# Transformer block: sparse attention, convolution branch, and gated FFN by Strassen products

A Trainium2 kernel in Tile, and a series of changes to it. Each change is traced through the code, then its result is given.

The kernel computes one transformer block for 1024 tokens of width 1024, with the fp32 operands of most of its weight products split into a high and a low F32R part and three matmuls per product. The FFN up projection runs over 22 chunks of 128 channels; per chunk seven products, `P1` to `P7`, accumulate in PSUM tiles of tags `B1`, `B2` and `B3`, and `slot(c, k)` interleaves them with the next chunk's weight preparation and the previous chunk's convolution taps. The taps write `a_d` and `g_d` in DRAM, from which `hidden` and `down` form the FFN output two chunks at a time. Every tile has a tag with a fixed number of slots, taken at its first write and released after its last reader, and semaphores follow the data dependencies. Inside the `tc.manual_schedule` blocks the tensor, scalar, vector and gpsimd engines run in written order; outside them ready work may be reordered.

## The inputs

The reference program's inputs, by name, type and shape:

~~~text
x: float32 [1, 1024, 1024]
p: float32 [1, 1, 1024, 256]
positions: int32 [1, 1024]
norm_mix_g: float32 [1, 1024]
w_in: float32 [1, 1024, 4376]
pe_k: float32 [1, 32, 64]
pe_v: float32 [1, 32, 64]
cmp_k_w1: float32 [1, 2048, 128]
cmp_k_w2: float32 [1, 128, 64]
cmp_v_w1: float32 [1, 2048, 128]
cmp_v_w2: float32 [1, 128, 64]
conv_dw_w: float32 [1, 31, 1, 512]
conv_dw_b: float32 [1, 512]
conv_ln_g: float32 [1, 512]
conv_ln_b: float32 [1, 512]
w_a: float32 [1, 512, 1024]
w_b: float32 [1, 512, 1024]
w_o: float32 [1, 1024, 1024]
norm_ffn_g: float32 [1, 1024]
w_up: float32 [1, 1024, 5632]
ffn_dw_w: float32 [1, 3, 1, 5632]
ffn_dw_b: float32 [1, 5632]
w_down: float32 [1, 2816, 1024]
norm_ple_g: float32 [1, 1024]
w_ple_gate: float32 [1, 1024, 1024]
w_ple_proj: float32 [1, 256, 1024]
norm_final_g: float32 [1024]
~~~

## The kernel

This version passes the check below. Parts that the changes do not touch are left out, as marked.

~~~python
from contextlib import ExitStack
import numpy as np
import concourse.bass as bass
import concourse.tile as tile
from concourse import mybir
from concourse._compat import with_exitstack
F32 = mybir.dt.float32
F32R = mybir.dt.float32r
BF16 = mybir.dt.bfloat16
I32 = mybir.dt.int32
AF = mybir.ActivationFunctionType
OP = mybir.AluOpType
AX = mybir.AxisListType
P = 128
T = 1024
D = 1024
KD = D // P
NCH = T // P
FFN = 2816
NF = FFN // P
CONV_CH = 512
CONV_W = 31
NEG = -1e30
EPS = 1e-6
N_CMP = 63
FG = 2
NGA = 4
C_Q, C_KC, C_VC, C_SEL, C_WIN, C_GLU, C_GA, C_GB = 0, 512, 640, 768, 1024, 1304, 2328, 3352
O_GMIX, O_GFFN, O_GPLE, O_GFIN = 0, 8, 16, 24
O_CW = 32
O_CB = O_CW + 4 * CONV_W
O_LG = O_CB + 4
O_LB = O_LG + 4
O_FW = O_LB + 4
O_FB = O_FW + 44 * 3
O_PEK = O_FB + 44
O_PEV = O_PEK + 16
N_PAR = O_PEV + 16
INV_FREQ = [float(np.float32(500000.0) ** (-np.float32(i) / np.float32(16))) for i in range(0, 16, 2)]
MAGIC = 12582912.0
TWO_PI = 2.0 * float(np.pi)
# ... lines 42 to 45 left out
def block_kernel(ctx, tc, xT, pT, pos, par_d, w_in, ck1, ck2, cv1, cv2, w_a, w_b, w_o, w_up, w_down,
                 w_pg, w_pp, outT):
    nc = tc.nc
    sb = ctx.enter_context(tc.tile_pool(name="sb", bufs=1))
    dr = ctx.enter_context(tc.tile_pool(name="dr", bufs=1, space=bass.MemoryType.DRAM))
    BUFS = {"sums": 3, "nm": 4, "rr": 3, "H": 4, "M": 4}
    count = [0]
    pools, where = {}, {}
    def open_pool(name, side=None, **bufs):
        pool = tc.tile_pool(name=name, bufs=1, side=side, reuse_waits="tile")
        pools[name] = pool, pool.__enter__(), bufs
        where.update({tag: pools[name][1] for tag in bufs})
        BUFS.update(bufs)
    def close_pool(*names):
        for name in names:
            pool, tiles, bufs = pools.pop(name)
            pool.__exit__(None, None, None)
            for tag in [tag for tag in bufs if where[tag] is tiles]:
                del where[tag]
    def t(tag, shape, dt=F32):
        count[0] += 1
        return where.get(tag, sb).tile(shape, dt, name=f"{tag}_{count[0]}", tag=tag, bufs=BUFS.get(tag, 1))
# ... lines 68 to 72 left out
    PB = {}
    psum = [None, None]
    def psum_banks(**banks):
        if psum[0] is not None:
            psum[0].__exit__(None, None, None)
        psum[0] = tc.tile_pool(name="ps", bufs=1, space=bass.MemoryType.PSUM, reuse_waits="tile")
        psum[1] = psum[0].__enter__()
        PB.clear()
        PB.update(banks)
    def ps(tag, shape):
        count[0] += 1
        return psum[1].tile(shape, F32, name=f"ps{tag}_{count[0]}", tag="ps" + tag, bufs=PB[tag])
    conv_ps = tc.tile_pool(name="conv_ps", bufs=1, space=bass.MemoryType.PSUM, reuse_waits="tile")
    conv_banks = conv_ps.__enter__()
    psum_banks(A=2, PT=1, F=1)
    def f(ap):
        return ap.bitcast(F32)
    HALF = [slice(0, 512), slice(512, 1024)]
    def split_w(raw, shape, hi_tag="wh", lo_tag="wl", eng=nc.gpsimd):
        hi = t(hi_tag, shape, F32R)
        lo = t(lo_tag, shape, F32R)
        nc.scalar.activation(hi, raw, AF.Copy)
        eng.tensor_tensor(lo, raw, f(hi), op=OP.subtract)
        return hi, lo
    def load_w(src, shape, hi_tag="wh", lo_tag="wl", raw_tag="raw", eng=nc.gpsimd):
        raw = t(raw_tag, shape)
        nc.sync.dma_start(raw, src)
        return split_w(raw, shape, hi_tag, lo_tag, eng)
    def mm3(out, lh, ll, rh, rl, start, stop):
        nc.tensor.matmul(out, lh, rh, start=start, stop=False)
        nc.tensor.matmul(out, lh, rl, start=False, stop=False)
        return nc.tensor.matmul(out, ll, rh, start=False, stop=stop)
    def product(pz, w, xh, xl, o=0):
        n = len(xh)
        for k in range(n):
            hi, lo = w[0][:, k, o:o + P], w[1][:, k, o:o + P]
            for s in HALF:
                nc.tensor.matmul(pz[:, s], hi, xh[k][:, s], start=k == 0, stop=False)
                nc.tensor.matmul(pz[:, s], hi, xl[k][:, s], start=False, stop=False)
            for s in HALF:
                nc.tensor.matmul(pz[:, s], lo, xh[k][:, s], start=False, stop=k == n - 1)
    def wcols(w, c0, n, k0=0, k1=KD):
        return w[k0 * P:k1 * P, c0:c0 + n].rearrange("(k p) c -> p k c", p=P)
    par = sb.tile([P, N_PAR], F32, name="par")
    nc.sync.dma_start(par, par_d)
    ident = sb.tile([P, P], F32, name="ident")
# ... lines 119 to 121 left out
    ones = sb.tile([P, 1], F32, name="ones")
    nc.vector.memset(ones, 1.0)
    Rs = t("Rs", [P, T])
    rT = sb.tile([P, NCH], F32, name="rT")
    rTs = sb.tile([P, NCH], F32, name="rTs")
    mhalf = sb.tile([P, NCH], F32, name="mhalf")
# ... lines 128 to 142 left out
    def rstd(sq, *tags):
        return rstd_part([sq[0]], 0, 4, *tags) + rstd_part([sq[1]], 4, 4, *tags)
    def queued_after(*marks):
        st = ExitStack()
        for m in marks:
            st.enter_context(tc.issue_after(m.ins))
        return st
    def split_gain(j, src, goff, uh, ul):
        g = par[:, goff + j:goff + j + 1]
        hi = nc.scalar.activation(uh, src, AF.Copy, scale=g)
        return hi, nc.vector.scalar_tensor_tensor(ul, src, g, f(uh), op0=OP.mult, op1=OP.subtract)
    def add_sq_half(j, src, sq, hf, eng):
        if j == 0:
            nc.scalar.activation(sq[hf], src[:, HALF[hf]], AF.Square)
        else:
            s = t("PW", [P, 512])
            nc.scalar.activation(s, src[:, HALF[hf]], AF.Square)
            eng.tensor_tensor(sq[hf], sq[hf], s, op=OP.add)
    def new_sq():
        return [t("PW", [P, 512]) for _ in range(2)]
    def add_sq(j, src, sq, *engs):
        for hf in range(2):
            add_sq_half(j, src, sq, hf, engs[hf % len(engs)])
# ... lines 166 to 186 left out
    rTh = sb.tile([P, NCH], F32, name="rTh")
    nc.vector.tensor_scalar(rTh, rT, 0.5, None, op0=OP.mult)
    scr = t("Q", [P, T])
    msk = sb.tile([P, 6, P], BF16, name="msk")
# ... lines 191 to 201 left out
    cmask = sb.tile([P, 120], BF16, name="cmask")
    nc.vector.tensor_copy(cmask, cms)
    valid = sb.tile([P, 1], F32, name="valid")
# ... lines 205 to 207 left out
    NP = NCH + 1
    posi = sb.tile([P, NP], I32, name="posi")
# ... lines 210 to 213 left out
    posf = sb.tile([P, NP], F32, name="posf")
# ... lines 215 to 219 left out
    cosT = sb.tile([P, NP, 8], F32, name="cosT")
    sinT = sb.tile([P, NP, 8], F32, name="sinT")
# ... lines 222 to 229 left out
    PIF = 3.1415925
# ... lines 231 to 241 left out
        def vw(a):
            a = a[:shape[0], :n]
            if len(shape) == 4:
                return a.rearrange("p (a b c) -> p a b c", b=shape[2], c=shape[3])
            if len(shape) == 3:
                return a.rearrange("p (a b) -> p a b", b=shape[2])
            return a
# ... lines 249 to 258 left out
    def z_tile(*w):
        pz = ps("A", [P, T])
        product(pz, w, uh, ul)
        return pz
    pending = []
    def bg(n):
        for _ in range(min(n, len(pending))):
            pending.pop(0)()
# ... lines 267 to 270 left out
    def conv(j, y):
        a = conv_banks.tile([P, T], F32, name=f"conv_{j}", tag="conv", bufs=1)
        nc.vector.tensor_scalar(a, y, cw[:, j, CONV_W - 1:CONV_W], par[:, O_CB + j:O_CB + j + 1], op0=OP.mult, op1=OP.add)
        for s in range(1, CONV_W):
            w = cw[:, j, CONV_W - 1 - s:CONV_W - s]
            nc.vector.scalar_tensor_tensor(a[:, s:], y[:, :T - s], w, a[:, s:], op0=OP.mult, op1=OP.add)
        acc[j] = t("H", [P, T])
        nc.scalar.activation(acc[j], a, AF.Copy)
# ... lines 279 to 289 left out
    W1 = (("k", ck1, "V", O_PEK), ("v", cv1, "K", O_PEV))
    def times_r(dst, pz, early):
        if early:
            nc.scalar.activation(dst, pz, AF.Copy)
            nc.vector.tensor_tensor(dst, dst, Rs, op=OP.mult)
        else:
            nc.vector.tensor_tensor(dst, pz, Rs, op=OP.mult)
# ... lines 297 to 312 left out
    c_d = dr.tile([CONV_CH, T], F32, name="c_d")
# ... lines 314 to 348 left out
    ga_d = dr.tile([D, T], F32, name="ga_d")
    gb_d = dr.tile([D, T], F32, name="gb_d")
    kcmp = sb.tile([P, 2, 64], F32R, name="kcmp")
    vcmp = sb.tile([64, 2, P], F32R, name="vcmp")
# ... lines 353 to 369 left out
            def mv(x):
                return x[:, :, j:j + 8 * (N_CMP - 1) + 1:8].rearrange("p g n -> p n g")
# ... lines 372 to 429 left out
    gates = sb.tile([P, NCH, 24], F32, name="gates")
# ... lines 431 to 475 left out
    q_d = dr.tile([2, T, 256], F32, name="q_d")
    for g in range(2):
        def evac_q(c, pz, g=g):
            z = t("PW", [P, 4, 64])
            nc.scalar.activation(z, pz, AF.Copy, scale=rTs[:, c:c + 1])
            rope(z[:, :, 0:16], cosT[:, c, None, :].to_broadcast([P, 4, 8]),
                 sinT[:, c, None, :].to_broadcast([P, 4, 8]), [P, 4, 8])
            nc.sync.dma_start(q_d[g, c * P:(c + 1) * P, :], z)
# ... lines 484 to 495 left out
    def later(n, fn):
        delayed.setdefault(clock[0] + n, []).append(fn)
    def tick():
        for fn in delayed.pop(clock[0], []):
            fn()
        clock[0] += 1
# ... lines 502 to 506 left out
        def c_load():
            j = len(crs)
            cr = t("M" if j % 2 else "raw", [P, T])
            nc.sync.dma_start(cr, c_d[j * P:(j + 1) * P, :])
            crs.append(cr)
        ch, cl = [], []
        def c_split():
            j = len(ch)
            hi, lo = t("U1", [P, T], F32R), t("U1", [P, T], F32R)
            ch.append(hi)
            cl.append(lo)
            if j + 2 < 4:
                c_load()
            def split(cr=crs[j]):
                nc.scalar.activation(hi, cr, AF.Copy, scale=0.5)
                nc.vector.scalar_tensor_tensor(lo, cr, 0.5, f(hi), op0=OP.mult, op1=OP.subtract)
            later(0, split)
# ... lines 524 to 543 left out
                def out(j=j, s=s, pz=pz, dst=dst):
                    g_t = t("M", [P, 512])
                    nc.vector.tensor_tensor(g_t, pz, Rs[:, s], op=OP.mult)
                    def out2():
                        nc.scalar.activation(g_t, g_t, AF.Tanh, scale=0.5)
                        nc.sync.dma_start(dst[j * P:(j + 1) * P, s], g_t)
                    later(1, out2)
# ... lines 551 to 574 left out
    def blocks_of(br, c):
        lo = 0 if br == "sel" or c < 4 else c - 4
        return list(range(lo, c + 1))
# ... lines 578 to 588 left out
    def q_load(c, g):
        qr = t("M", [P, 4, 2, 64])
        qv = q_d[g, c * P:(c + 1) * P, :].rearrange("p (h d) -> p h d", d=64)
        for a in range(2):
            nc.sync.dma_start(qr[:, :, a, :], qv)
        Qs[c, g] = qr
    def q_prep(c, g):
        qr = Qs[c, g]
        pq = ps("PT", [P, 4, P])
        for h in range(4):
            nc.tensor.transpose(pq[:, h, :], qr[:, h].rearrange("p a d -> p (a d)"), ident)
        Q = Qs[c, g] = t("Q", [P, 4, 2, P], F32R)
        nc.scalar.activation(Q[:, :, 0, :], pq, AF.Copy)
        nc.vector.tensor_tensor(Q[:, :, 1, :], pq, f(Q[:, :, 0, :]), op=OP.subtract)
    def score_steps(c, g, pair):
        steps = []
        for b, br in ((1, "sel"), (2, "win")):
            runs = runs_of(br, c)
            W = len(blocks_of(br, c)) * P
            st = {}
            def step(a, r, br=br, b=b, runs=runs, W=W, st=st):
                Q, K = Qs[c, g], kst[br, g]
                h = 2 * pair + a
                if r == 0:
                    if a == 0:
                        st["sums"] = t("sums", [P, 2])
                    st["p"] = probs[c, g, br, h] = t("PS", [P, T]) if br == "sel" else t("PW", [P, 640])
                    st["nm"] = t("nm", [P, 2])
                p, nm, sums = st["p"], st["nm"], st["sums"]
                i0, n, o, m0 = runs[r]
                pS = ps("S", [P, 512])
                for v in range(2):
                    nc.tensor.matmul(pS[:, :n * P], Q[:, h, v, :], K[:, i0 * P:(i0 + n) * P], start=v == 0,
                                     stop=v == 1)
                nc.vector.tensor_tensor_reduce(out=p[:, o:o + n * P], in0=pS[:, :n * P],
                                               in1=mrow[:, m0 * P:(m0 + n) * P], scale=-1.0,
                                               scalar=nm[:, 0:1] if r else 3e38, op0=OP.add, op1=OP.min,
                                               accum_out=nm[:, r:r + 1])
                if r + 1 < len(runs):
                    return
                def ex():
                    nc.scalar.activation(p[:, :W], p[:, :W], AF.Exp, bias=nm[:, r:r + 1], scale=-1.0,
                                         accum_out=sums[:, a:a + 1])
                later(1, ex)
                if a == 1:
                    def norm():
                        rr = t("rr", [P, 2])
                        nc.vector.reciprocal(rr, sums)
                        for x in range(2):
                            y = probs[c, g, br, 2 * pair + x]
                            i = b * 8 + g * 4 + 2 * pair + x
                            nc.gpsimd.tensor_scalar(y[:, :W], y[:, :W], rr[:, x:x + 1], gates[:, c, i:i + 1],
                                                    op0=OP.mult, op1=OP.mult)
                    later(2, norm)
            for a in range(2):
                for r in range(len(runs)):
                    steps.append(lambda a=a, r=r, step=step: step(a, r))
        return steps
    def cmp_scores(c, g):
        Q = Qs[c, g]
# ... lines 649 to 657 left out
        nc.gpsimd.tensor_tensor(p, p, nm[:, :, None].to_broadcast([P, 4, 64]), op=OP.subtract)
        def b1():
            nc.scalar.activation(p, p, AF.Exp)
        def b2():
            nc.vector.tensor_reduce(sums, p, AX.X, OP.add)
            rr = t("rrc", [P, 4])
            nc.vector.reciprocal(rr, sums)
            for h in range(4):
                nc.gpsimd.tensor_scalar(p[:, h, :], p[:, h, :], rr[:, h:h + 1],
                                        gates[:, c, g * 4 + h:g * 4 + h + 1], op0=OP.mult, op1=OP.mult)
        later(1, b1)
        later(2, b2)
    def cmp_out(c, g):
# ... lines 671 to 674 left out
        pt = t("PT", [P, 2, 4, P], F32R)
        nc.scalar.activation(pt[0:64, 0], pT_[0:64], AF.Copy)
        nc.vector.tensor_tensor(pt[0:64, 1], pT_[0:64], f(pt[0:64, 0]), op=OP.subtract)
        def pv():
            pO = pOs[c, g] = ps("O", [P, 4, P])
            for a in range(2):
                nc.tensor.matmul(pO, vcmp[:, g, :], pt[0:64, a], start=a == 0, stop=False, skip_group_check=True)
        later(1, pv)
    def out_steps(c, g, pair):
        todo = [(br, i, kb) for br in ("sel", "win") for i, kb in enumerate(blocks_of(br, c))]
        cols = slice(2 * pair, 2 * pair + 2)
        def step(n):
            two = todo[n:n + 2]
            m = len(two)
            last = n + 2 >= len(todo)
            pT_ = ps("PT", [P, 2, 2, P])
            for x, (br, i, kb) in enumerate(two):
                for a in range(2):
                    nc.tensor.transpose(pT_[:, x, a, :], probs[c, g, br, 2 * pair + a][:, i * P:(i + 1) * P], ident)
            pt = t("PT", [P, 2, 2, 2, P], F32R)
            nc.scalar.activation(pt[:, 0, :m], pT_[:, :m], AF.Copy)
            def rest():
                nc.vector.tensor_tensor(pt[:, 1, :m], pT_[:, :m], f(pt[:, 0, :m]), op=OP.subtract)
            def pv():
                pO = pOs[c, g]
                for x, (br, i, kb) in enumerate(two):
                    for a in range(2):
                        nc.tensor.matmul(pO[:, cols], vst[br, kb // 4][:, kb % 4, g, :], pt[:, a, x], start=False,
                                         stop=last and x == m - 1 and a == 1, skip_group_check=True)
                if last and pair == 1:
                    later(1, lambda: flush(c, g))
            later(1, pv)
            return rest
        return [lambda n=n: step(n) for n in range(0, len(todo), 2)]
    def flush(c, g):
        pO = pOs[c, g]
        tm = t("M", [64, 4, P])
        nc.scalar.activation(tm, pO[64:P], AF.Copy)
        def add():
            for par_ in range(2):
                for hh in range(2):
                    h = 2 * hh + par_
                    nc.vector.tensor_tensor(oT[2 * g + hh][par_ * 64:(par_ + 1) * 64, c * P:(c + 1) * P],
                                            pO[0:64, h, :], tm[:, h, :], op=OP.add)
        later(1, add)
    with tc.manual_schedule(engines={nc.tensor.engine, nc.scalar.engine, nc.vector.engine, nc.gpsimd.engine}):
# ... lines 721 to 728 left out
        for i in range(-1, len(jobs)):
# ... lines 730 to 735 left out
            for s in range(n):
# ... lines 737 to 740 left out
                if 0 <= k < len(outs):
                    rest = outs[k]()
                if rest is not None:
                    rest()
                if s < len(sc):
# ... lines 746 to 761 left out
    def half_k(j, xh, xl, w):
        pz = ps("A", [P, T])
        product(pz, w, xh, xl, (j % 2) * P)
        return pz
    oh, ol = [], []
    for k in range(4):
        hi, lo = t("K", [P, T], F32R), t("M" if k < 2 else "V", [P, T], F32R)
        nc.scalar.activation(hi, oT[k], AF.Copy)
        nc.vector.tensor_tensor(lo, oT[k], f(hi), op=OP.subtract)
        oh.append(hi)
        ol.append(lo)
    mtags = ["PS"] * 4 + ["Q"] * 2 + ["PT"] * 2 + ["U1"] * 8
    mh, ml = [], []
    first_wo = []
    for j in range(KD):
        if j % 2 == 0:
            w = load_w(wcols(w_a, j * P, 256, 0, 4), [P, 4, 256])
        if j == KD - 2:
            first_wo.append(load_w(wcols(w_o, 0, P), [P, KD, P]))
        pz = half_k(j, oh, ol, w)
        if j == KD - 1:
            first_wo.append(load_w(wcols(w_o, P, P), [P, KD, P]))
        g_t = t("M", [P, T])
        nc.sync.dma_start(g_t, ga_d[j * P:(j + 1) * P, :])
        nc.vector.scalar_tensor_tensor(g_t, g_t, 1.0, pz, op0=OP.add, op1=OP.mult)
        nc.gpsimd.tensor_tensor(g_t, g_t, tb[j], op=OP.add)
        hi, lo = t(mtags[2 * j], [P, T], F32R), t(mtags[2 * j + 1], [P, T], F32R)
        nc.scalar.activation(hi, g_t, AF.Copy, scale=0.5)
        nc.vector.scalar_tensor_tensor(lo, g_t, 0.5, f(hi), op0=OP.mult, op1=OP.subtract)
        mh.append(hi)
        ml.append(lo)
    close_pool("a2", "a3", "a4")
    open_pool("bw", "right", r0=2, A11=1, A12=1)
    open_pool("x1", "right", B11=4, B21=4)
    open_pool("a2", "right", K=4)
    psum_banks(A=2, R=1, Q=1, X=2)
    h_d = dr.tile([D, T], F32, name="h_d")
    pp_d = dr.tile([D, T], F32, name="pp_d")
    a_d = dr.tile([FFN, T], F32, name="a_d")
    g_d = dr.tile([FFN, T], F32, name="g_d")
    N1, N2 = HALF
    ops = {}
    def op_hi(name, src):
        o = t(name, [P, 2, 512], F32R)
        nc.scalar.activation(o[:, 0, :], src, AF.Copy)
        return o
    def op_lo(o, src, eng=nc.vector):
        return eng.tensor_tensor(o[:, 1, :], src, f(o[:, 0, :]), op=OP.subtract)
    def x_op(name, src):
        o = op_hi(name, src)
        op_lo(o, src)
        ops.setdefault(name, []).append(o)
    def normed(j, s, pr):
        g = par[:, O_GFFN + j:O_GFFN + j + 1]
        nc.vector.scalar_tensor_tensor(xs[j][:, s], xs[j][:, s], g, pr, op0=OP.mult, op1=OP.mult)
    def rs_sum(sqs, c0):
        pt = ps("X", [P, 4])
        for c in range(4):
            for i, sq in enumerate(sqs):
                nc.tensor.matmul(pt[:, c:c + 1], sq[:, c * P:(c + 1) * P], ones, start=i == 0, stop=i + 1 == len(sqs))
        nc.vector.tensor_scalar(rT[:, c0:c0 + 4], pt, 1.0 / D, EPS, op0=OP.mult, op1=OP.add)
        nc.gpsimd.tensor_tensor(rT[:, c0:c0 + 4], rT[:, c0:c0 + 4], mhalf[:, c0:c0 + 4], op=OP.pow)
    def rs_row(c0):
        pr = ps("R", [P, 512])
        for c in range(4):
            nc.tensor.matmul(pr[:, c * P:(c + 1) * P], rT[:, c0 + c:c0 + c + 1].to_broadcast([P, P]), ident,
                             start=True, stop=True)
        return pr
    rw, W, sraw = {}, {}, {}
    def up_raw(c):
        rw[c] = t(f"r{c % 2}", [P, KD, P]), t(f"r{c % 2}", [P, KD, P])
        nc.sync.dma_start(rw[c][0], wcols(w_up, c * P, P))
        nc.sync.dma_start(rw[c][1], wcols(w_up, (NF + c) * P, P))
        fa, fg = [r.rearrange("p k c -> p (k c)") for r in rw[c]]
        rw[c] = {"A11": fa[:, N1], "A12": fa[:, N2], "A21": fg[:, N1], "A22": fg[:, N2]}
    def up_sum(name, c):
        r = rw[c]
        if name == "S4":
            o = sraw[c, "S2"]
            nc.vector.tensor_tensor(o, r["A12"], o, op=OP.subtract)
        else:
            o = ps("X", [P, 512])
            x, y, op = {"S1": (r["A21"], r["A22"], OP.add), "S3": (r["A11"], r["A21"], OP.subtract),
                        "S2": (sraw.get((c, "S1")), r["A11"], OP.subtract)}[name]
            nc.vector.tensor_tensor(o, x, y, op=op)
        sraw[c, name] = o
    def up_hi(name, c):
        W[c, name] = op_hi(name, sraw[c, name] if name[0] == "S" else rw[c][name])
    def up_lo(name, c):
        if name[0] == "S":
            op_lo(W[c, name], sraw[c, name])
        else:
            op_lo(W[c, name], rw[c][name], nc.gpsimd)
    def up_w(name, c):
        if name[0] == "S":
            up_sum(name, c)
        up_hi(name, c)
        up_lo(name, c)
    xs = [t("H" if j < 4 else "M", [P, T]) for j in range(KD)]
    last_sq = []
    for hf, s in enumerate(HALF):
        sq = ps("Q", [P, 512])
        for j in range(KD):
            w = first_wo.pop(0) if first_wo else load_w(wcols(w_o, j * P, P), [P, KD, P])
            ht = xs[j][:, s]
            nc.sync.dma_start(ht, xT[j * P:(j + 1) * P, s])
            pz = ps("A", [P, 512])
            for k in range(KD):
                mm3(pz, w[0][:, k, :], w[1][:, k, :], mh[k][:, s], ml[k][:, s], k == 0, k == KD - 1)
            nc.vector.tensor_tensor(ht, ht, pz, op=OP.add)
            nc.sync.dma_start(h_d[j * P:(j + 1) * P, s], ht)
            if j == 0:
                nc.scalar.activation(sq, ht, AF.Square)
# ... lines 875 to 883 left out
            if hf == 1 and j == 0:
                up_w("A11", 0)
                up_w("A12", 0)
            if hf == 1 and j == 1:
                rs_sum(last_sq, 0)
                pr = rs_row(0)
                for i in range(KD):
                    normed(i, N1, pr)
                    x_op("B11" if i < 4 else "B21", xs[i][:, N1])
        last_sq = [sq, x2]
    close_pool("a1")
    open_pool("b1", T1=4, T2=4, T3=4, S1=1, S2=1, S3=1, S4=1, A22=1)
    ph, pl = [], []
    for k in range(2):
        hi, lo = load_w(pT[k * P:(k + 1) * P, :], [P, T], "K", "K")
        ph.append(hi)
        pl.append(lo)
    pws = [load_w(wcols(w_pp, 0, 512, 0, 2), [P, 2, 512])]
    def up_product(pz, w, x, first, last):
        w = w.rearrange("p a (k c) -> p a k c", c=P)
        for k in range(4):
            hi, lo, xh, xl = w[:, 0, k, :], w[:, 1, k, :], x[k][:, 0, :], x[k][:, 1, :]
            nc.tensor.matmul(pz, hi, xh, start=first and k == 0, stop=False, skip_group_check=True)
            nc.tensor.matmul(pz, hi, xl, start=False, stop=False, skip_group_check=True)
            nc.tensor.matmul(pz, lo, xh, start=False, stop=last and k == 3, skip_group_check=True)
    B, z, conv_a = {}, {}, {}
    def P1(c):
        B[c, 1] = ps("B1", [P, 512])
        up_product(B[c, 1], W[c, "A11"], ops["B11"], True, False)
    def P5(c):
        B[c, 3] = ps("B3", [P, 512])
        up_product(B[c, 3], W[c, "S1"], ops["T1"], True, False)
    def P6(c):
        B[c, 2] = ps("B2", [P, 512])
        up_product(B[c, 2], W[c, "S2"], ops["T2"], True, False)
    def P2(c):
        up_product(B[c, 1], W[c, "A12"], ops["B21"], False, True)
    def P7(c):
        up_product(B[c, 2], W[c, "S3"], ops["T3"], False, False)
    def P4(c):
        up_product(B[c, 2], W[c, "A22"], ops["T4"], False, True)
    def P3(c):
        up_product(B[c, 3], W[c, "S4"], ops["B22"], False, True)
    def first_tap(c, g):
        cc = c + NF * g
        a = conv_a[c, g] = t("M", [P, T])
        nc.scalar.activation(a, z[c, g], AF.Identity, scale=par[:, O_FW + 3 * cc + 2:O_FW + 3 * cc + 3],
                             bias=par[:, O_FB + cc:O_FB + cc + 1])
    def tap(c, g, i):
        a, v, w = conv_a[c, g], z[c, g], O_FW + 3 * (c + NF * g) + 2 - i
        nc.vector.scalar_tensor_tensor(a[:, i:], v[:, :T - i], par[:, w:w + 1], a[:, i:], op0=OP.mult, op1=OP.add)
        if i == 2:
            nc.sync.dma_start((g_d if g else a_d)[c * P:(c + 1) * P, :], a)
    def add(out, x, y):
        nc.vector.tensor_tensor(out, x, y, op=OP.add)
    zs1 = {}
    def get_s1(c):
        zs1[c] = t("PW", [P, 512])
        nc.scalar.activation(zs1[c], B[c, 1], AF.Copy)
    prod, slots = {1: P1, 2: P2, 3: P3, 4: P4, 5: P5, 6: P6, 7: P7}, 7
    def slot(c, k, extra):
        more = c + 1 < NF
        late = c > 0
        if k == 0:
            P6(c)
            if late:
                if more:
                    up_sum("S1", c + 1)
                    up_hi("S1", c + 1)
                tap(c - 1, 1, 1)
                if more:
                    up_lo("S1", c + 1)
        elif k == 1:
            z[c, 0], z[c, 1] = t("H", [P, T]), t("H", [P, T])
            P2(c) if late else None
            add(z[c, 0][:, N2], zs1[c], B[c, 2])
            if late:
                if more:
                    up_sum("S2", c + 1)
                    up_hi("S2", c + 1)
                first_tap(c - 1, 0)
                if more:
                    up_lo("S2", c + 1)
        elif k == 2:
            P7(c)
            nc.scalar.activation(z[c, 0][:, N1], B[c, 1], AF.Copy)
            if more:
                up_w("A12", c + 1)
            if late:
                tap(c - 1, 1, 2)
        elif k == 3:
            if more:
                P1(c + 1)
            add(z[c, 1][:, N2], zs1[c], B[c, 2])
            add(z[c, 1][:, N2], z[c, 1][:, N2], B[c, 3])
            if late and more:
                up_w("S3", c + 1)
        elif k == 4:
            P4(c)
            if more:
                get_s1(c + 1)
            if c + 2 < NF:
                up_w("A11", c + 2)
            if late:
                tap(c - 1, 0, 1)
        elif k == 5:
            P3(c)
            add(z[c, 1][:, N1], zs1[c], B[c, 2])
            if more:
                up_w("A22", c + 1)
            if late:
                tap(c - 1, 0, 2)
        else:
            if more:
                P5(c + 1)
            add(z[c, 0][:, N2], z[c, 0][:, N2], B[c, 3])
            if late and more:
                up_w("S4", c + 1)
            first_tap(c, 1)
            if c + 3 < NF:
                up_raw(c + 3)
        for e in extra:
            e()
    def hidden(c, tags, eng=nc.sync):
        tf, tth, tfs = tags
        a, g_t, th = t(tf, [P, T]), t(tf, [P, T]), t(tth, [P, T])
        hi, lo = t(tfs, [P, T], F32R), t(tfs, [P, T], F32R)
        eng.dma_start(g_t, g_d[c * P:(c + 1) * P, :])
        eng.dma_start(a, a_d[c * P:(c + 1) * P, :])
        def one():
            nc.scalar.activation(th, g_t, AF.Tanh, scale=0.5)
            nc.vector.scalar_tensor_tensor(a, th, 1.0, a, op0=OP.add, op1=OP.mult)
        def two():
            nc.gpsimd.tensor_tensor(a, a, g_t, op=OP.mult)
        def three():
            nc.scalar.activation(hi, a, AF.Copy, scale=0.5)
            nc.vector.scalar_tensor_tensor(lo, a, 0.5, f(hi), op0=OP.mult, op1=OP.subtract)
        return (hi, lo), [one, two, three]
    with tc.manual_schedule(engines={nc.tensor.engine, nc.scalar.engine, nc.vector.engine, nc.gpsimd.engine}):
        pzs = {}
        def p_mm(j):
            pzs[j] = ps("A", [P, T])
            product(pzs[j], pws[j // 4], ph, pl, (j % 4) * P)
        def p_out(j):
            for s in HALF:
                o = t("PW", [P, 512])
                nc.scalar.activation(o, pzs[j][:, s], AF.Copy)
                nc.sync.dma_start(pp_d[j * P:(j + 1) * P, s], o)
        p_mm(0)
        for name in ("S1", "S2"):
            up_w(name, 0)
        rs_sum(last_sq, 4)
        pws.append(load_w(wcols(w_pp, 512, 512, 0, 2), [P, 2, 512]))
        p_mm(1)
        pr = rs_row(4)
        p_out(0)
        up_w("S3", 0)
        up_w("S4", 0)
        p_mm(2)
        p_out(1)
        def t1_raw(i):
            normed(i, N2, pr)
            t1[i] = ps("X", [P, 512])
            nc.vector.tensor_tensor(t1[i], xs[i][:, N2], xs[i][:, N1], op=OP.subtract)
            x_hi("T1", t1[i])
        def t1_lo(i):
            op_lo(ops["T1"][i], t1[i])
        def x_hi(name, src, tag=None):
            ops.setdefault(name, []).append(op_hi(tag or name, src))
        def t2_raw(i):
            x1, x2 = xs[i], xs[i + 4]
            normed(i + 4, N2, pr)
            nc.vector.tensor_tensor(x1[:, N2], x2[:, N2], x1[:, N2], op=OP.subtract)
            nc.vector.tensor_tensor(x1[:, N1], x1[:, N2], x1[:, N1], op=OP.add)
            x_hi("T2", x1[:, N1])
        def t2_lo(i):
            op_lo(ops["T2"][i], xs[i][:, N1])
        t1 = {}
        t1_raw(0)
        t1_raw(1)
        p_mm(3)
        p_out(2)
        t1_lo(0)
        t1_raw(2)
        t1_lo(1)
        p_mm(4)
        t1_raw(3)
        p_out(3)
        t1_lo(2)
        t1_lo(3)
        p_mm(5)
        p_out(4)
        t2_raw(0)
        t2_raw(1)
        p_mm(6)
        p_out(5)
        t2_lo(0)
        t2_raw(2)
        t2_lo(1)
        p_mm(7)
        p_out(6)
        t2_raw(3)
        t2_lo(2)
        t2_lo(3)
        p_out(7)
        up_hi("A22", 0)
        op_lo(W[0, "A22"], rw[0]["A22"])
        close_pool("a2")
        open_pool("b2", "right", r1=2, T4=2)
        up_raw(1)
        psum_banks(B1=2, B2=2, B3=2, X=2)
        for i in range(4):
            x_hi("T3", xs[i][:, N2])
        P1(0)
        P5(0)
        get_s1(0)
        P2(0)
        for i in range(4):
            op_lo(ops["T3"][i], xs[i][:, N2])
        up_raw(2)
        def t4(i):
            nc.vector.tensor_tensor(xs[i + 4][:, N1], xs[i + 4][:, N1], xs[i][:, N1], op=OP.subtract)
            x_hi("T4", xs[i + 4][:, N1], ("T4", "T4", "raw", "raw")[i])
        def t4_lo(i):
            op_lo(ops["T4"][i], xs[i + 4][:, N1])
        def b22(i):
            x_hi("B22", xs[i + 4][:, N2], ("wh", "wh", "wl", "wl")[i])
        def b22_lo(i):
            op_lo(ops["B22"][i], xs[i + 4][:, N2])
        L = lambda g, *v: lambda: g(*v)
        extras = {(0, 0): [L(up_w, "A11", 1), L(t4, 0), L(t4, 1)],
                  (0, 1): [L(t4_lo, 0), L(t4, 2), L(t4_lo, 1)], (0, 2): [L(t4, 3), L(t4_lo, 2), L(t4_lo, 3)],
                  (0, 3): [L(b22, 0), L(b22, 1), L(b22_lo, 0), L(b22, 2), L(b22_lo, 1)],
                  (0, 4): [L(b22, 3), L(b22_lo, 2), L(b22_lo, 3), L(up_w, "S1", 1)],
                  (0, 5): [L(up_w, "S2", 1)], (0, 6): [L(up_w, "S3", 1), L(up_w, "S4", 1)]}
        x0, x1 = NF - 1, NF - 2
        groups = [list(range(g0, min(g0 + FG, NF))) for g0 in range(0, NF, FG)]
        first_fs, first_ws, steps = [], [], []
        def first_hidden(c, *tags):
            fs, st = hidden(c, tags)
            first_fs.append(fs)
            steps.extend(st)
        def step(n):
            for _ in range(n):
                steps.pop(0)()
        def first_down(c, eng):
            first_ws.append(load_w(w_down[c * P:(c + 1) * P, :], [P, D], "T2", "T2", "T1", eng))
        extras.update({(x1, 3): [L(first_hidden, 0, "r0", "A11", "B11")], (x1, 4): [L(step, 1)], (x1, 5): [L(step, 1)],
                       (x1, 6): [L(step, 1), L(first_hidden, 1, "T1", "S1", "B11")],
                       (x0, 1): [L(step, 1), L(first_down, 0, nc.vector)], (x0, 3): [L(step, 1)],
                       (x0, 4): [L(first_down, 1, nc.vector)], (x0, 5): [L(step, 1)]})
        for c in range(NF):
            for k in range(slots):
                slot(c, k, extras.get((c, k), []))
        c = NF - 1
        tap(c, 1, 1)
        first_tap(c, 0)
        tap(c, 1, 2)
        tap(c, 0, 1)
        tap(c, 0, 2)
        psum_banks(O=8)
        h = [None] * KD
        def down_mm(ws, fs, j, parts):
            js = slice(j * P, (j + 1) * P)
            pds = [ps("O", [P, s.stop - s.start]) for s in parts]
            n = len(ws)
            for i in range(n):
                for s, pd in zip(parts, pds):
                    nc.tensor.matmul(pd, ws[i][0][:, js], fs[i][0][:, s], start=i == 0, stop=False)
                    nc.tensor.matmul(pd, ws[i][0][:, js], fs[i][1][:, s], start=False, stop=False)
                for s, pd in zip(parts, pds):
                    nc.tensor.matmul(pd, ws[i][1][:, js], fs[i][0][:, s], start=False, stop=i == n - 1)
            return pds
        def down_add(pds, j, parts):
            for s, pd in zip(parts, pds):
                nc.vector.tensor_tensor(h[j][:, s], h[j][:, s], pd, op=OP.add)
        def down(ws, fs, j, parts, early=lambda: None):
            pds = down_mm(ws, fs, j, parts)
            early()
            down_add(pds, j, parts)
        def next_group(cs, tags):
            eng = nc.scalar if cs[0] == groups[1][0] else nc.sync
            (fa, a), (fb, b) = [hidden(c, ("F", "th", "fs"), eng) for c in cs]
            raws = [t("raw", [P, D]) for c in cs]
            for c, raw in zip(cs, raws):
                eng.dma_start(raw, w_down[c * P:(c + 1) * P, :])
            ws = []
            def weights(i):
                ws.append(split_w(raws[i], [P, D], *tags[i]))
            def both(*g):
                return lambda: [x() for x in g]
            steps = [a[0], both(a[1], b[0]), both(a[2], b[1]), lambda: weights(0), b[2], lambda: weights(1)]
            return (fa, fb), ws, steps
        fs, ws = first_fs, first_ws
        order = (0, 1, 4, 5, 2, 3, 6, 7)
        for g, cs in enumerate(groups[:-1]):
            if g == 0:
                for j in order:
                    h[j] = t("M" if j in (4, 5, 6, 7) else "H", [P, T])
                    nc.sync.dma_start(h[j], h_d[j * P:(j + 1) * P, :])
            else:
                nxt = next_group(groups[g + 1], (("X", "X"),) * 2 if g + 1 < len(groups) - 1 else (("dw", "dw"), ("g", "g")))
            if g == 0:
                for j in order[:4]:
                    down(ws, fs, j, HALF)
                pds = [down_mm(ws, fs, j, HALF) for j in order[4:]]
                close_pool("b2", "x1", "bw", "b1")
                open_pool("c1", "right", F=4, g=2)
                open_pool("c2", X=16, fs=8, dw=2, th=1)
                nxt = next_group(groups[1], (("X", "X"),) * 2)
                for i, st in enumerate(nxt[2]):
                    st()
                    if i < 4:
                        down_add(pds[i], order[4 + i], HALF)
            else:
                for i, j in enumerate(order):
                    down(ws, fs, j, HALF, nxt[2][i] if i < len(nxt[2]) else lambda: None)
            fs, ws = nxt[:2]
        prev = groups[-1], fs
    passes = [[(0, 4), (4, 2)], [(6, 2)]]
    def tokens(piece):
        return slice(piece[0] * P, (piece[0] + piece[1]) * P)
    psum_banks(A=3, O=3, PT=1, F=1)
    Rs = t("th", [P, T])
    sq3 = new_sq()
    sq3 = {(0, 4): sq3[0], (4, 2): sq3[1][:, 0:256], (6, 2): sq3[1][:, 256:512]}
    vh = [t("X", [P, T], F32R) for j in range(KD)]
    vl = [t("X", [P, T], F32R) for j in range(KD)]
    for pieces in passes:
        for j in range(KD):
            down(ws, prev[1], j, [tokens(piece) for piece in pieces])
            for piece in pieces:
                s = tokens(piece)
# ... lines 1217 to 1221 left out
    def final(j, pieces):
        s = slice(pieces[0][0] * P, (pieces[-1][0] + pieces[-1][1]) * P)
        g = par[:, O_GFIN + j:O_GFIN + j + 1]
        nc.vector.scalar_tensor_tensor(h[j][:, s], h[j][:, s], g, Rs[:, s], op0=OP.mult, op1=OP.mult)
        nc.sync.dma_start(outT[j * P:(j + 1) * P, s], h[j][:, s])
    for pieces in passes:
        sq4 = {piece: t("PW", [P, piece[1] * P]) for piece in pieces}
        for j in range(KD):
            eng = nc.vector if pieces is passes[1] and j % 2 else nc.gpsimd
            w = load_w(wcols(w_pg, j * P, P), [P, KD, P], eng=eng)
            for piece in pieces:
                s, m = tokens(piece), piece[1] * P
                pp = t("F", [P, m])
                nc.sync.dma_start(pp, pp_d[j * P:(j + 1) * P, s])
                pz = ps("A", [P, m])
                for k in range(KD):
                    mm3(pz, w[0][:, k, :], w[1][:, k, :], vh[k][:, s], vl[k][:, s], k == 0, k == KD - 1)
                if j == 0 and piece[0] < 6:
                    rstd_part([sq3[piece]], *piece)
                elif j == 3 and piece == (4, 2):
                    rstd_part([sq3[6, 2]], 6, 2)
                g_t = t("g", [P, m])
# ... lines 1244 to 1258 left out
    psum[0].__exit__(None, None, None)
    close_pool("c1", "c2", "wp")
def kernel(x, p, positions, norm_mix_g, w_in, pe_k, pe_v, cmp_k_w1, cmp_k_w2, cmp_v_w1, cmp_v_w2, conv_dw_w,
           conv_dw_b, conv_ln_g, conv_ln_b, w_a, w_b, w_o, norm_ffn_g, w_up, ffn_dw_w, ffn_dw_b, w_down,
           norm_ple_g, w_ple_gate, w_ple_proj, norm_final_g):
    import concourse.bacc as _bacc
    from concourse.bass_utils import run_bass_kernel_spmd as _run
    def cols(v):
        return np.asarray(v).reshape(-1, P).T
    def taps(w, k):
        w = np.asarray(w).reshape(k, -1, P)
        return w.transpose(2, 1, 0).reshape(P, -1)
# ... lines 1271 to 1274 left out
    ins = [("xT", np.asarray(x)[0].T), ("pT", np.asarray(p)[0, 0].T), ("pos", np.asarray(positions)[0]),
           ("par", packed), ("w_in", w_in[0]), ("ck1", cmp_k_w1[0]), ("ck2", cmp_k_w2[0]),
           ("cv1", cmp_v_w1[0]), ("cv2", cmp_v_w2[0]), ("w_a", w_a[0]), ("w_b", w_b[0]), ("w_o", w_o[0]),
           ("w_up", w_up[0]), ("w_down", w_down[0]), ("w_pg", w_ple_gate[0]), ("w_pp", w_ple_proj[0])]
    nc = _bacc.Bacc("TRN2", target_bir_lowering=False, num_devices=1)
    arrays, args = {}, []
    for name, a in ins:
        a = np.ascontiguousarray(a)
        arrays[f"in_{name}"] = a
        args.append(nc.dram_tensor(f"in_{name}", a.shape, mybir.dt.from_np(a.dtype), kind="ExternalInput").ap())
    args.append(nc.dram_tensor("outT", (D, T), F32, kind="ExternalOutput").ap())
    with tile.TileContext(nc, schedule_with_timeline_sim=True) as tc:
        block_kernel(tc, *args)
    r = _run(nc, [arrays], core_ids=[0])
    return np.ascontiguousarray(r.results[0]["outT"].T)[None]
~~~

## The check

Each version is built for the chip and then run in the instruction-level simulator with its race detector on. The run must end, and the outputs must be finite and agree with the reference within bounds. A version can fail by a data race (a PSUM bank conflict among them), a semaphore race, a deadlock, NaN or inf, wrong values, a read of memory that it has not written, or a refusal by the build. The simulator fills memory that was never written with NaN and refuses most reads of bytes that still belong to an earlier tile. Tile gives a tile its slot at its first write; tiles of one tag take their slots in the order in which the code first writes them, while other ready work may be reordered; a deadlock over slots is found when the kernel is built.

## Change 1, to the kernel above

~~~diff
--- before.py
+++ after.py
@@ -776,11 +776,9 @@
     for j in range(KD):
         if j % 2 == 0:
             w = load_w(wcols(w_a, j * P, 256, 0, 4), [P, 4, 256])
-        if j == KD - 2:
-            first_wo.append(load_w(wcols(w_o, 0, P), [P, KD, P]))
+        if j >= KD - 2:
+            first_wo.append(load_w(wcols(w_o, (j - KD + 2) * P, P), [P, KD, P]))
         pz = half_k(j, oh, ol, w)
-        if j == KD - 1:
-            first_wo.append(load_w(wcols(w_o, P, P), [P, KD, P]))
         g_t = t("M", [P, T])
         nc.sync.dma_start(g_t, ga_d[j * P:(j + 1) * P, :])
         nc.vector.scalar_tensor_tensor(g_t, g_t, 1.0, pz, op0=OP.add, op1=OP.mult)
@@ -1038,7 +1036,6 @@
         pr = rs_row(4)
         p_out(0)
         up_w("S3", 0)
-        up_w("S4", 0)
         p_mm(2)
         p_out(1)
         def t1_raw(i):
@@ -1071,6 +1068,7 @@
         p_out(3)
         t1_lo(2)
         t1_lo(3)
+        up_w("S4", 0)
         p_mm(5)
         p_out(4)
         t2_raw(0)
~~~

The change issues the second first_wo load before the last half_k product, and moves up_w("S4", 0) from after up_w("S3", 0) to after t1_lo(3). Two things are to be checked: whether wh, wl and raw have slots for the earlier load while w awaits half_k, and whether the two X slots serve t1_raw and t1_lo while the S2 tile is kept for S4.

Between the new and the old place of the second load stands only `half_k`, which writes an `A` tile, so `raw`, `wh` and `wl` tiles keep their order of first writes. If the load must wait for the slots of `w`, their last readers are the matmuls of `half_k`, which need nothing from that load. The loop is outside `tc.manual_schedule`, so they can go first. That place holds.

`psum_banks(A=2, R=1, Q=1, X=2)` gives `X` two slots. One is held by the S2 tile, because `up_sum("S4", 0)` later takes `o = sraw[c, "S2"]` and works in place. The other passes from S1 to `pt` of `rs_sum`, to S3, then to `t1[0]` in `t1_raw(0)`. `t1_raw(1)` now asks for a third `X` tile, written on the vector engine.

`t1[0]` is released only after `t1_lo(0)`, and S2 only after `up_w("S4", 0)`. Both are vector work written behind `t1_raw(1)`, and the block's `tc.manual_schedule` keeps vector in that order. Two slots are held, zero are free, and each release waits behind the request: a deadlock.

Verdict: it deadlocks.

Result: the version deadlocked.

~~~text
DeadlockException: Deadlock detected!
Tile r0_1752_9106 (needed by I-9108, InstDMACopy from kernel.py::831) is waiting for a slot of tag 'r0' of pool 'bw' (bufs=2); all of that tag's slots are held by r0_1619_8347, r0_1620_8348.
Tile psX_1714_8892 (needed by I-8893, InstTensorTensor from kernel.py::1044) is waiting for a slot of tag 'psX' of pool 'ps' (bufs=2); all of that tag's slots are held by psX_1697_8816, psX_1712_8887.
Tile psA_1721_8922 (needed by I-8923, InstMatmult from kernel.py::110) is waiting for a slot of tag 'psA' of pool 'ps' (bufs=2); all of that tag's slots are held by psA_1709_8867, psA_1716_8896.
If the tiles on a line above must be live at the same time, raise bufs= for their tag or give some of them another tag.
  line 1284, in kernel: with tile.TileContext(nc, schedule_with_timeline_sim=True) as tc:
~~~

## Change 2, to the kernel above

~~~diff
--- before.py
+++ after.py
@@ -899,9 +899,9 @@
         ph.append(hi)
         pl.append(lo)
     pws = [load_w(wcols(w_pp, 0, 512, 0, 2), [P, 2, 512])]
-    def up_product(pz, w, x, first, last):
+    def up_product(pz, w, x, first, last, k0=0, k1=4):
         w = w.rearrange("p a (k c) -> p a k c", c=P)
-        for k in range(4):
+        for k in range(k0, k1):
             hi, lo, xh, xl = w[:, 0, k, :], w[:, 1, k, :], x[k][:, 0, :], x[k][:, 1, :]
             nc.tensor.matmul(pz, hi, xh, start=first and k == 0, stop=False, skip_group_check=True)
             nc.tensor.matmul(pz, hi, xl, start=False, stop=False, skip_group_check=True)
@@ -916,8 +916,8 @@
     def P6(c):
         B[c, 2] = ps("B2", [P, 512])
         up_product(B[c, 2], W[c, "S2"], ops["T2"], True, False)
-    def P2(c):
-        up_product(B[c, 1], W[c, "A12"], ops["B21"], False, True)
+    def P2(c, *ks):
+        up_product(B[c, 1], W[c, "A12"], ops["B21"], False, True, *ks)
     def P7(c):
         up_product(B[c, 2], W[c, "S3"], ops["T3"], False, False)
     def P4(c):
@@ -955,7 +955,7 @@
                     up_lo("S1", c + 1)
         elif k == 1:
             z[c, 0], z[c, 1] = t("H", [P, T]), t("H", [P, T])
-            P2(c) if late else None
+            P2(c, *((0, 2) if c == NF - 1 else ()))
             add(z[c, 0][:, N2], zs1[c], B[c, 2])
             if late:
                 if more:
@@ -974,6 +974,8 @@
         elif k == 3:
             if more:
                 P1(c + 1)
+            else:
+                nc.scalar.activation(z[c, 0][:, N1], B[c, 1], AF.Copy)
             add(z[c, 1][:, N2], zs1[c], B[c, 2])
             add(z[c, 1][:, N2], z[c, 1][:, N2], B[c, 3])
             if late and more:
@@ -1095,9 +1097,8 @@
         for i in range(4):
             x_hi("T3", xs[i][:, N2])
         P1(0)
+        get_s1(0)
         P5(0)
-        get_s1(0)
-        P2(0)
         for i in range(4):
             op_lo(ops["T3"][i], xs[i][:, N2])
         up_raw(2)
@@ -1118,7 +1119,7 @@
                   (0, 5): [L(up_w, "S2", 1)], (0, 6): [L(up_w, "S3", 1), L(up_w, "S4", 1)]}
         x0, x1 = NF - 1, NF - 2
         groups = [list(range(g0, min(g0 + FG, NF))) for g0 in range(0, NF, FG)]
-        first_fs, first_ws, steps = [], [], []
+        first_fs, first_ws, steps, raws = [], [], [], []
         def first_hidden(c, *tags):
             fs, st = hidden(c, tags)
             first_fs.append(fs)
@@ -1126,12 +1127,18 @@
         def step(n):
             for _ in range(n):
                 steps.pop(0)()
-        def first_down(c, eng):
-            first_ws.append(load_w(w_down[c * P:(c + 1) * P, :], [P, D], "T2", "T2", "T1", eng))
+        def first_raw(c, tag):
+            raws.append(t(tag, [P, D]))
+            nc.sync.dma_start(raws[-1], w_down[c * P:(c + 1) * P, :])
+        def first_down(tag, eng):
+            first_ws.append(split_w(raws.pop(0), [P, D], tag, tag, eng))
         extras.update({(x1, 3): [L(first_hidden, 0, "r0", "A11", "B11")], (x1, 4): [L(step, 1)], (x1, 5): [L(step, 1)],
-                       (x1, 6): [L(step, 1), L(first_hidden, 1, "T1", "S1", "B11")],
-                       (x0, 1): [L(step, 1), L(first_down, 0, nc.vector)], (x0, 3): [L(step, 1)],
-                       (x0, 4): [L(first_down, 1, nc.vector)], (x0, 5): [L(step, 1)]})
+                       (x1, 6): [L(step, 1), L(first_hidden, 1, "T1", "S1", "B11"), L(first_raw, 0, "T1"), L(first_raw, 1, "T1")],
+                       (x0, 0): [L(step, 1)],
+                       (x0, 1): [L(step, 1), L(first_down, "T2", nc.gpsimd)], (x0, 3): [L(step, 1)],
+                       (x0, 4): [L(first_down, "T2", nc.vector)],
+                       (x0, 2): [L(first_hidden, 2, "r0", "A11", "B21"), L(first_hidden, 3, "r1", "S1", "B21"),
+                                 L(first_raw, 2, "T1"), L(first_raw, 3, "T1")]})
         for c in range(NF):
             for k in range(slots):
                 slot(c, k, extras.get((c, k), []))
@@ -1162,7 +1169,7 @@
             early()
             down_add(pds, j, parts)
         def next_group(cs, tags):
-            eng = nc.scalar if cs[0] == groups[1][0] else nc.sync
+            eng = nc.scalar if cs[0] == groups[2][0] else nc.sync
             (fa, a), (fb, b) = [hidden(c, ("F", "th", "fs"), eng) for c in cs]
             raws = [t("raw", [P, D]) for c in cs]
             for c, raw in zip(cs, raws):
@@ -1174,31 +1181,38 @@
                 return lambda: [x() for x in g]
             steps = [a[0], both(a[1], b[0]), both(a[2], b[1]), lambda: weights(0), b[2], lambda: weights(1)]
             return (fa, fb), ws, steps
-        fs, ws = first_fs, first_ws
+        fs, ws = first_fs[:2], first_ws[:2]
         order = (0, 1, 4, 5, 2, 3, 6, 7)
+        for j in order:
+            h[j] = t("M" if j >= 4 else "H", [P, T])
+            nc.sync.dma_start(h[j], h_d[j * P:(j + 1) * P, :])
+        both = lambda *g: lambda: [x() for x in g]
+        a1, b1 = steps[:3], steps[3:]
+        early = [a1[0], both(a1[1], b1[0]), both(a1[2], b1[1]), lambda: first_down("T3", nc.gpsimd), b1[2],
+                 lambda: first_down("T3", nc.gpsimd)]
         for g, cs in enumerate(groups[:-1]):
             if g == 0:
-                for j in order:
-                    h[j] = t("M" if j in (4, 5, 6, 7) else "H", [P, T])
-                    nc.sync.dma_start(h[j], h_d[j * P:(j + 1) * P, :])
-            else:
-                nxt = next_group(groups[g + 1], (("X", "X"),) * 2 if g + 1 < len(groups) - 1 else (("dw", "dw"), ("g", "g")))
-            if g == 0:
+                for i, j in enumerate(order):
+                    down(ws, fs, j, HALF, early[i] if i < len(early) else lambda: None)
+                fs, ws = first_fs[2:], first_ws[2:]
+            elif g == 1:
                 for j in order[:4]:
                     down(ws, fs, j, HALF)
                 pds = [down_mm(ws, fs, j, HALF) for j in order[4:]]
                 close_pool("b2", "x1", "bw", "b1")
-                open_pool("c1", "right", F=4, g=2)
+                open_pool("c1", "right", g=2, F=4)
                 open_pool("c2", X=16, fs=8, dw=2, th=1)
-                nxt = next_group(groups[1], (("X", "X"),) * 2)
+                nxt = next_group(groups[2], (("X", "X"),) * 2)
                 for i, st in enumerate(nxt[2]):
                     st()
                     if i < 4:
                         down_add(pds[i], order[4 + i], HALF)
+                fs, ws = nxt[:2]
             else:
+                nxt = next_group(groups[g + 1], (("X", "X"),) * 2 if g + 1 < len(groups) - 1 else (("dw", "dw"), ("g", "g")))
                 for i, j in enumerate(order):
                     down(ws, fs, j, HALF, nxt[2][i] if i < len(nxt[2]) else lambda: None)
-            fs, ws = nxt[:2]
+                fs, ws = nxt[:2]
         prev = groups[-1], fs
     passes = [[(0, 4), (4, 2)], [(6, 2)]]
     def tokens(piece):
~~~

The change issues P2 for every chunk in slot, gives it a k range for the last, copies z[c, 0] again there, and prepares the second down group's inputs early in up-phase buffers. Two things are to be checked: whether the last chunk's B[c, 1] receives all four k blocks of A12 by B21 before its final copy, and whether the T1 slots for first_raw come free in the issued order.

`NF` is 22, so for c = 21 the call at k == 1 expands to `P2(21, 0, 2)`, and `range(k0, k1)` covers blocks 0 and 1 only. At k == 2 `slot` runs `P7(c)` and then the copy of `B[c, 1]`; at k == 3 the new `else` branch copies the same bank again, with no `P2` in between. `B[21, 1]` therefore holds all of `A11` by `B11` but only half of `A12` by `B21`: blocks 2 and 3, contraction rows 768 to 1023, are absent from both copies. Chunks 0 to 20 pass an empty tuple and get all four blocks before their copy at k == 2.

`T1` has 4 slots, last read as operands by `P5(21)` at (20, 6). `first_hidden(1, ...)` and two `first_raw` calls then fill them. By (21, 1) `two` has read `g_t` and `first_down` has read the first raw tile, so the `first_raw` loads of (21, 2) find two slots.

`z[21, 0][:, N1]` reaches `first_tap(c, 0)` without a quarter of its contraction. The last 128 FFN channels are wrong for tokens 0 to 511, and so is the output.

Verdict: it gives wrong values.

Result: the version gave wrong values.

~~~text
output 0 (1, 1024, 1024): relative error 3.755e-02 (under 2e-2 is asked for); farthest at (0, 433, 609): -2.474677085876465 for -1.8299649953842163
~~~

## Change 3, to the kernel above

~~~diff
--- before.py
+++ after.py
@@ -776,11 +776,9 @@
     for j in range(KD):
         if j % 2 == 0:
             w = load_w(wcols(w_a, j * P, 256, 0, 4), [P, 4, 256])
-        if j == KD - 2:
-            first_wo.append(load_w(wcols(w_o, 0, P), [P, KD, P]))
+        if j >= KD - 2:
+            first_wo.append(load_w(wcols(w_o, (j - KD + 2) * P, P), [P, KD, P]))
         pz = half_k(j, oh, ol, w)
-        if j == KD - 1:
-            first_wo.append(load_w(wcols(w_o, P, P), [P, KD, P]))
         g_t = t("M", [P, T])
         nc.sync.dma_start(g_t, ga_d[j * P:(j + 1) * P, :])
         nc.vector.scalar_tensor_tensor(g_t, g_t, 1.0, pz, op0=OP.add, op1=OP.mult)
~~~

The change issues the second first_wo load before the half_k product of the last j instead of after it, with both loads now in one branch. Two things are to be checked: whether wh, wl and raw can supply slots for that load while w is still to be read by half_k, and whether first_wo still holds w_o column blocks 0 and 1 in the order in which they are popped.

For j == 6 one `load_w` of 256 columns fills `w`, and `half_k` reads its two halves at j == 6 and j == 7. The moved load writes one tile each of `raw`, `wh` and `wl`. Between its new and its old place stands only `half_k`, whose sole new tile is `ps("A", [P, T])`, so the three tags keep their order of first writes: `w`, block 0, block 1.

A slot is taken at the first write, so the earlier `load_w` call takes none by itself. If block 1 must wait for the slots of `w`, their last readers are the matmuls of `half_k` at j == 7. Those need `w`, `oh`, `ol` and an `A` slot, and nothing from the waiting load. The loop is outside `tc.manual_schedule`, so they issue while it waits, and the slots come free.

`(j - KD + 2) * P` is 0 at j == 6 and 128 at j == 7, and `j >= KD - 2` holds for these two only. `first_wo.pop(0)` returns them at j == 0 and j == 1 of the first half, where `wcols(w_o, j * P, P)` would begin at 0 and 128.

Verdict: it passes the check.

Result: the version passed the check.

## Change 4, to the kernel above

This one passes the check and is taken as given; a later change starts from it.

~~~diff
--- before.py
+++ after.py
@@ -1118,7 +1118,7 @@
                   (0, 5): [L(up_w, "S2", 1)], (0, 6): [L(up_w, "S3", 1), L(up_w, "S4", 1)]}
         x0, x1 = NF - 1, NF - 2
         groups = [list(range(g0, min(g0 + FG, NF))) for g0 in range(0, NF, FG)]
-        first_fs, first_ws, steps = [], [], []
+        first_fs, first_ws, steps, raws = [], [], [], []
         def first_hidden(c, *tags):
             fs, st = hidden(c, tags)
             first_fs.append(fs)
~~~

## Change 5, on top of change 3

~~~diff
--- before.py
+++ after.py
@@ -1069,6 +1069,7 @@
         p_out(3)
         t1_lo(2)
         t1_lo(3)
+        up_w("S4", 0)
         p_mm(5)
         p_out(4)
         t2_raw(0)
~~~

The change adds a call of up_w("S4", 0) after t1_lo(3), while the call after up_w("S3", 0) stays. Two things are to be checked: whether sraw[0, "S2"] holds the operand that up_sum needs for S4 at each call, and whether the two X slots serve t1_raw and t1_lo in the issued order while that tile is in use up to the added call.

In `up_sum`, name "S4" takes `o = sraw[c, "S2"]` and subtracts in place. The first call, after `up_w("S3", 0)`, turns that tile into A12 minus S2. The added call reads the same tile, so it would form A12 minus (A12 minus S2) and leave S2's value in `W[0, "S4"]`, which `P3(0)` reads. That is a wrong operand, but a deadlock over slots is found when the kernel is built, before any value exists.

`X` has two slots under `psum_banks(A=2, R=1, Q=1, X=2)`. The S2 tile now has its last accessors in the added call, behind `t1_lo(3)`, so it keeps one slot through all of `t1_raw`. The other slot passes from S1 to `pt`, to S3, and to `t1[0]`.

`t1_raw(1)` then needs a slot for `t1[1]`, whose first write is a vector subtraction. `t1[0]` leaves after `t1_lo(0)`, and S2 after the added `up_w`. Both are vector instructions written later, and `tc.manual_schedule` keeps vector in written order. Vector waits at `t1_raw(1)` for releases queued behind it, so the build ends in a deadlock.

Verdict: it deadlocks.

Result: the version deadlocked.

~~~text
DeadlockException: Deadlock detected!
Tile r0_1753_9110 (needed by I-9112, InstDMACopy from kernel.py::831) is waiting for a slot of tag 'r0' of pool 'bw' (bufs=2); all of that tag's slots are held by r0_1619_8347, r0_1620_8348.
Tile psX_1715_8896 (needed by I-8897, InstTensorTensor from kernel.py::1045) is waiting for a slot of tag 'psX' of pool 'ps' (bufs=2); all of that tag's slots are held by psX_1697_8816, psX_1713_8891.
Tile psA_1722_8926 (needed by I-8927, InstMatmult from kernel.py::110) is waiting for a slot of tag 'psA' of pool 'ps' (bufs=2); all of that tag's slots are held by psA_1710_8871, psA_1717_8900.
If the tiles on a line above must be live at the same time, raise bufs= for their tag or give some of them another tag.
  line 1285, in kernel: with tile.TileContext(nc, schedule_with_timeline_sim=True) as tc:
~~~

## Change 6, on top of change 4

~~~diff
--- before.py
+++ after.py
@@ -899,9 +899,9 @@
         ph.append(hi)
         pl.append(lo)
     pws = [load_w(wcols(w_pp, 0, 512, 0, 2), [P, 2, 512])]
-    def up_product(pz, w, x, first, last):
+    def up_product(pz, w, x, first, last, k0=0, k1=4):
         w = w.rearrange("p a (k c) -> p a k c", c=P)
-        for k in range(4):
+        for k in range(k0, k1):
             hi, lo, xh, xl = w[:, 0, k, :], w[:, 1, k, :], x[k][:, 0, :], x[k][:, 1, :]
             nc.tensor.matmul(pz, hi, xh, start=first and k == 0, stop=False, skip_group_check=True)
             nc.tensor.matmul(pz, hi, xl, start=False, stop=False, skip_group_check=True)
@@ -916,8 +916,8 @@
     def P6(c):
         B[c, 2] = ps("B2", [P, 512])
         up_product(B[c, 2], W[c, "S2"], ops["T2"], True, False)
-    def P2(c):
-        up_product(B[c, 1], W[c, "A12"], ops["B21"], False, True)
+    def P2(c, *ks):
+        up_product(B[c, 1], W[c, "A12"], ops["B21"], False, True, *ks)
     def P7(c):
         up_product(B[c, 2], W[c, "S3"], ops["T3"], False, False)
     def P4(c):
@@ -955,7 +955,7 @@
                     up_lo("S1", c + 1)
         elif k == 1:
             z[c, 0], z[c, 1] = t("H", [P, T]), t("H", [P, T])
-            P2(c) if late else None
+            P2(c, *((0, 2) if c == NF - 1 else ()))
             add(z[c, 0][:, N2], zs1[c], B[c, 2])
             if late:
                 if more:
@@ -966,7 +966,10 @@
                     up_lo("S2", c + 1)
         elif k == 2:
             P7(c)
-            nc.scalar.activation(z[c, 0][:, N1], B[c, 1], AF.Copy)
+            if not more:
+                P2(c, 2, 4)
+            else:
+                nc.scalar.activation(z[c, 0][:, N1], B[c, 1], AF.Copy)
             if more:
                 up_w("A12", c + 1)
             if late:
@@ -974,6 +977,8 @@
         elif k == 3:
             if more:
                 P1(c + 1)
+            else:
+                nc.scalar.activation(z[c, 0][:, N1], B[c, 1], AF.Copy)
             add(z[c, 1][:, N2], zs1[c], B[c, 2])
             add(z[c, 1][:, N2], z[c, 1][:, N2], B[c, 3])
             if late and more:
@@ -1095,9 +1100,8 @@
         for i in range(4):
             x_hi("T3", xs[i][:, N2])
         P1(0)
+        get_s1(0)
         P5(0)
-        get_s1(0)
-        P2(0)
         for i in range(4):
             op_lo(ops["T3"][i], xs[i][:, N2])
         up_raw(2)
@@ -1126,12 +1130,18 @@
         def step(n):
             for _ in range(n):
                 steps.pop(0)()
-        def first_down(c, eng):
-            first_ws.append(load_w(w_down[c * P:(c + 1) * P, :], [P, D], "T2", "T2", "T1", eng))
+        def first_raw(c, tag):
+            raws.append(t(tag, [P, D]))
+            nc.sync.dma_start(raws[-1], w_down[c * P:(c + 1) * P, :])
+        def first_down(tag, eng):
+            first_ws.append(split_w(raws.pop(0), [P, D], tag, tag, eng))
         extras.update({(x1, 3): [L(first_hidden, 0, "r0", "A11", "B11")], (x1, 4): [L(step, 1)], (x1, 5): [L(step, 1)],
-                       (x1, 6): [L(step, 1), L(first_hidden, 1, "T1", "S1", "B11")],
-                       (x0, 1): [L(step, 1), L(first_down, 0, nc.vector)], (x0, 3): [L(step, 1)],
-                       (x0, 4): [L(first_down, 1, nc.vector)], (x0, 5): [L(step, 1)]})
+                       (x1, 6): [L(step, 1), L(first_hidden, 1, "T1", "S1", "B11"), L(first_raw, 0, "T1"), L(first_raw, 1, "T1")],
+                       (x0, 0): [L(step, 1)],
+                       (x0, 1): [L(step, 1), L(first_down, "T2", nc.gpsimd)], (x0, 3): [L(step, 1)],
+                       (x0, 4): [L(first_down, "T2", nc.vector)],
+                       (x0, 2): [L(first_hidden, 2, "r0", "A11", "B21"), L(first_hidden, 3, "r1", "S1", "B21"),
+                                 L(first_raw, 2, "T1"), L(first_raw, 3, "T1")]})
         for c in range(NF):
             for k in range(slots):
                 slot(c, k, extras.get((c, k), []))
@@ -1162,7 +1172,7 @@
             early()
             down_add(pds, j, parts)
         def next_group(cs, tags):
-            eng = nc.scalar if cs[0] == groups[1][0] else nc.sync
+            eng = nc.scalar if cs[0] == groups[2][0] else nc.sync
             (fa, a), (fb, b) = [hidden(c, ("F", "th", "fs"), eng) for c in cs]
             raws = [t("raw", [P, D]) for c in cs]
             for c, raw in zip(cs, raws):
@@ -1174,31 +1184,38 @@
                 return lambda: [x() for x in g]
             steps = [a[0], both(a[1], b[0]), both(a[2], b[1]), lambda: weights(0), b[2], lambda: weights(1)]
             return (fa, fb), ws, steps
-        fs, ws = first_fs, first_ws
+        fs, ws = first_fs[:2], first_ws[:2]
         order = (0, 1, 4, 5, 2, 3, 6, 7)
+        for j in order:
+            h[j] = t("M" if j >= 4 else "H", [P, T])
+            nc.sync.dma_start(h[j], h_d[j * P:(j + 1) * P, :])
+        both = lambda *g: lambda: [x() for x in g]
+        a1, b1 = steps[:3], steps[3:]
+        early = [a1[0], both(a1[1], b1[0]), both(a1[2], b1[1]), lambda: first_down("T3", nc.gpsimd), b1[2],
+                 lambda: first_down("T3", nc.gpsimd)]
         for g, cs in enumerate(groups[:-1]):
             if g == 0:
-                for j in order:
-                    h[j] = t("M" if j in (4, 5, 6, 7) else "H", [P, T])
-                    nc.sync.dma_start(h[j], h_d[j * P:(j + 1) * P, :])
-            else:
-                nxt = next_group(groups[g + 1], (("X", "X"),) * 2 if g + 1 < len(groups) - 1 else (("dw", "dw"), ("g", "g")))
-            if g == 0:
+                for i, j in enumerate(order):
+                    down(ws, fs, j, HALF, early[i] if i < len(early) else lambda: None)
+                fs, ws = first_fs[2:], first_ws[2:]
+            elif g == 1:
                 for j in order[:4]:
                     down(ws, fs, j, HALF)
                 pds = [down_mm(ws, fs, j, HALF) for j in order[4:]]
                 close_pool("b2", "x1", "bw", "b1")
-                open_pool("c1", "right", F=4, g=2)
+                open_pool("c1", "right", g=2, F=4)
                 open_pool("c2", X=16, fs=8, dw=2, th=1)
-                nxt = next_group(groups[1], (("X", "X"),) * 2)
+                nxt = next_group(groups[2], (("X", "X"),) * 2)
                 for i, st in enumerate(nxt[2]):
                     st()
                     if i < 4:
                         down_add(pds[i], order[4 + i], HALF)
+                fs, ws = nxt[:2]
             else:
+                nxt = next_group(groups[g + 1], (("X", "X"),) * 2 if g + 1 < len(groups) - 1 else (("dw", "dw"), ("g", "g")))
                 for i, j in enumerate(order):
                     down(ws, fs, j, HALF, nxt[2][i] if i < len(nxt[2]) else lambda: None)
-            fs, ws = nxt[:2]
+                fs, ws = nxt[:2]
         prev = groups[-1], fs
     passes = [[(0, 4), (4, 2)], [(6, 2)]]
     def tokens(piece):
~~~

The change issues P2 for every chunk in slot, splits it over two steps for the last with a later copy of B[c, 1], and prepares the second down group's inputs in up-phase buffers. Two things are to be checked: whether z[c, 0] takes each B[c, 1] only after all four k blocks, and whether the B21, T1 and r0 slots reused by first_hidden and first_raw are released in the issued order.

At k == 1 chunks 0 to 20 pass an empty tuple, so `P2` runs k = 0 to 3 before the copy at k == 2. Chunk 0 is included because the `late` test is gone, and `get_s1(0)` already saved its P1 part. For c = 21 blocks 0 and 1 come at k == 1, blocks 2 and 3 at k == 2, the copy at k == 3; `first_tap(c, 0)` reads `z[21, 0]` after the loop. Every `P2` matmul has `start` False, and the Trainium skill (PSUM — Partial Sum Buffer) says such a matmul adds where the written bit is set, as `P1` left it.

`T1` has 4 slots, last read as operands by `P5(21)` at (20, 6); `first_hidden(1, ...)` and two `first_raw` calls refill them. By (21, 1) `two` has read `g_t` and `first_down` the first raw tile, which frees two for the loads at (21, 2). The `r0` pair of chunk 0 is last read by `two` at (20, 5) and by `three` at (20, 6). The new `B21` tiles are first written by `three` inside `early`, behind `P2(21, 2, 4)`. Six steps have run by (21, 3), leaving six for `a1` and `b1`.

Verdict: it passes the check.

Result: the version passed the check.
